# A change to a kernel

A Trainium2 kernel in Tile. Each change is traced through the code before it is run; then its result is given, and at the end why.

## The inputs

From the reference program:

~~~python
D_MODEL = 1024
BATCH = 1
SEQ = 1024
DEPTH = 1
GDN_HEADS = 4
GDN_DK = 128
GDN_DV = 128
GDN_CONV = 4
GDN_CHUNK = 64
NSA_HEADS = 8
NSA_KV_HEADS = 2
NSA_DH = 64
CMP_BLOCK = 32
CMP_STRIDE = 16
CMP_HIDDEN = 256
SEL_BLOCK = 64
SEL_TOPK = 16
SEL_Q_BLOCK = 64
WINDOW = 512
WIN_Q_BLOCK = 128
FORCE_SCORE = 1e9
D_FF = 2816
FFN_CONV = 3
DN_ALPHA = (2 * DEPTH) ** 0.25
DN_BETA = (8 * DEPTH) ** -0.25
LN_EPS = 1e-5
RMS_EPS = 1e-6
GDN_QK = GDN_HEADS * GDN_DK
GDN_VW = GDN_HEADS * GDN_DV
NSA_QW = NSA_HEADS * NSA_DH
NSA_KVW = NSA_KV_HEADS * NSA_DH
IN_SIZES = (GDN_QK, GDN_QK, GDN_VW, GDN_VW, GDN_HEADS, GDN_HEADS,
            NSA_QW, NSA_KVW, NSA_KVW, NSA_KVW, NSA_KVW, NSA_KVW, NSA_KVW, 3 * NSA_HEADS,
            2 * D_MODEL)
D_IN = sum(IN_SIZES)
IN_SPLIT = [int(v) for v in np.cumsum(IN_SIZES)[:-1]]
kernel_name = "hybrid_gdn_nsa_convffn_deepnorm"
~~~

The reference program's inputs, by name, type and shape:

~~~text
x: float32 [1, 1024, 1024]
w_in: float32 [1, 1024, 5408]
gdn_conv_w: float32 [1, 4, 1536]
gdn_a_log: float32 [1, 4]
gdn_dt_bias: float32 [1, 4]
gdn_norm_w: float32 [1, 128]
cmp_pos_k: float32 [1, 32, 64]
cmp_w1_k: float32 [1, 2048, 256]
cmp_w2_k: float32 [1, 256, 64]
cmp_pos_v: float32 [1, 32, 64]
cmp_w1_v: float32 [1, 2048, 256]
cmp_w2_v: float32 [1, 256, 64]
w_branch_gdn: float32 [1, 512, 1024]
w_branch_nsa: float32 [1, 512, 1024]
w_out: float32 [1, 1024, 1024]
ln1_g: float32 [1, 1024]
ln1_b: float32 [1, 1024]
w_up: float32 [1, 1024, 5632]
ffn_conv_w: float32 [1, 3, 5632]
w_down: float32 [1, 2816, 1024]
ln2_g: float32 [1, 1024]
ln2_b: float32 [1, 1024]
~~~

## The kernel

This version passes the check below. Parts that the changes do not touch are left out, as marked.

~~~python
import functools
import math
from contextlib import ExitStack
import concourse.bass as bass
import concourse.tile as tile
from concourse import mybir
from concourse.masks import make_identity
from concourse._compat import with_exitstack
F32 = mybir.dt.float32
F32R = mybir.dt.float32r
BF = mybir.dt.bfloat16
I32 = mybir.dt.int32
AF = mybir.ActivationFunctionType
OP = mybir.AluOpType
AX = mybir.AxisListType
T = 1024
D = 1024
NT = T // 128
KT = D // 128
NFF = 2816 // 128
MS = {mybir.EngineType.PE}
LNLAG = 3
CY = 12
CGB = 3
LF1, LF2 = (6, 7), (5, 6, 7)
WO2 = 1
Y0 = 4
WOS = [4, 5, 6, 7, 8, 9, 10, 11]
UNITS = [(t, g) for t in (1, 2, 3, 4, 5, 6, 7, 0) for g in range(2)]
PRE = [0.0, 0.04, 0.07, 0.1, 0.14, 0.2] + [0.72 + 0.05 * i for i in range(8)]
SCAN = [1.13 + 0.085 * i for i in range(8)] + [1.81, 1.86, 1.92]
def PLAN(z, M, QKV, F):
    return [[F(z, 1)] + M(3), QKV(1) + M(1), [F(z, 2)] + M(2), QKV(2) + M(1),
            [F(z, 3)] + M(2), QKV(3), M(3), M(3), M(1)]
HS = (slice(0, 512), slice(512, 1024))
ALPHA = 2.0 ** 0.25
BIG = 1e30
C_GQ, C_GK, C_GV, C_Z, C_BA, C_NQ = 0, 512, 1024, 1536, 2048, 2056
C_KC, C_VC, C_KS, C_VS, C_KW, C_VW, C_MIX = 2568, 2696, 2824, 2952, 3080, 3208, 3360
@with_exitstack
def hybrid_block_kernel(ctx: ExitStack, tc: tile.TileContext, x, w_in, gdn_conv_w, gdn_a_log,
                        gdn_dt_bias, gdn_norm_w, cmp_pos_k, cmp_w1_k, cmp_w2_k, cmp_pos_v,
                        cmp_w1_v, cmp_w2_v, w_branch_gdn, w_branch_nsa, w_out, ln1_g, ln1_b,
                        w_up, ffn_conv_w, w_down, ln2_g, ln2_b, out):
    nc = tc.nc
    PE, V, A, G = nc.tensor, nc.vector, nc.scalar, nc.gpsimd
    x2 = x[0]
    out2 = out[0]
    w_in, w_up, w_down, w_out = w_in[0], w_up[0], w_down[0], w_out[0]
    w_a, w_b = w_branch_gdn[0], w_branch_nsa[0]
    const = ctx.enter_context(tc.tile_pool(name="const", bufs=1))
    stream = ctx.enter_context(tc.tile_pool(name="stream", bufs=3))
    small = ctx.enter_context(tc.tile_pool(name="small", bufs=2))
    S6 = ctx.enter_context(tc.tile_pool(name="s6", bufs=6))
    psb = ctx.enter_context(tc.tile_pool(name="psb", bufs=2, space=bass.MemoryType.PSUM))
    pss = ctx.enter_context(tc.tile_pool(name="pss", bufs=4, space=bass.MemoryType.PSUM))
    dram = ctx.enter_context(tc.tile_pool(name="dram", bufs=1, space=bass.MemoryType.DRAM))
    def big():
        return psb.tile([128, 1024], F32, name="big", tag="big")
    def sm():
        return pss.tile([128, 512], F32, name="sm", tag="sm")
    def wtile():
        return stream.tile([128, 1024], F32, name="w", tag="w")
    def htile(tag):
        return stream.tile([128, 1024], F32R, name=tag, tag=tag)
    def split(w, n=1024):
        wh, wl = htile("wh"), htile("wl")
        A.activation(wh[:, :n], w[:, :n], AF.Copy)
        G.tensor_tensor(wl[:, :n], w[:, :n], wh[:, :n].bitcast(F32), op=OP.subtract)
        return wh, wl
    def load_cols(w, c0, nk, n=128):
        t = wtile()
        nc.sync.dma_start(t[:, :nk * n].rearrange("p (k c) -> p k c", c=n),
                          w.rearrange("(k p) c -> p k c", p=128)[:, :, c0:c0 + n])
        return t
    def mm(o, a, b, start=True, stop=True):
        PE.matmul(o, a, b, start=start, stop=stop, skip_group_check=True)
    ident = const.tile([128, 128], F32, name="ident")
    make_identity(nc, ident)
    identr = const.tile([128, 128], F32R, name="identr")
    V.tensor_copy(identr, ident)
    xT = {}
    for hf in range(2):
        for p in "hl":
            xT[p, hf] = S6.tile([128, KT, 512], F32R, name=f"xT{p}{hf}", tag="s")
    def row_bcast(src, n, name, pool=const, tag=None):
        t = pool.tile([128, n], F32, name=name, tag=tag or name)
        nc.sync.dma_start(t, bass.AP(tensor=src.tensor, offset=src.offset, ap=[[0, 128], [1, n]]))
        return t
    def asel(o, i, pattern, op, fill, base, cm):
        G.affine_select(out=o, in_=i, pattern=pattern, compare_op=op, fill=fill, base=base,
                        channel_multiplier=cm)
    ones = const.tile([128, 128], F32, name="ones")
    V.memset(ones, 1.0)
    gmask_cm = ctx.enter_context(ExitStack())
    gmask = gmask_cm.enter_context(tc.tile_pool(name="gmask", bufs=1))
    xin_cm = ctx.enter_context(ExitStack())
    xin = xin_cm.enter_context(tc.tile_pool(name="xin", bufs=1))
    zero = xin.tile([128, 128], F32, name="zero")
    V.memset(zero, 0.0)
    xi = [xin.tile([128, D], F32, name=f"x{tt}") for tt in range(NT)]
    vS = S6.tile([128, NT, 2, 4, 64], F32R, name="vS", tag="s")
    sp = gmask.tile([128, NT, 32], F32, name="sp")
    def load_x(tt):
        nc.sync.dma_start(xi[tt], x2[tt * 128:(tt + 1) * 128, :])
    for tt in range(2):
# ... lines 107 to 115 left out
        wh, wl = split(w, nk * 288)
        for k in range(nk):
            vw.append((wh[:, k * 288:(k + 1) * 288], wl[:, k * 288:(k + 1) * 288]))
    for tt in range(2, NT):
        load_x(tt)
    def turn_x(tt):
        ps = big()
        for k in range(KT):
            PE.transpose(ps[:, k * 128:(k + 1) * 128], xi[tt][:, k * 128:(k + 1) * 128], ident)
        psv = ps.rearrange("p (k c) -> p k c", k=KT)
        hf, o = tt // 4, (tt % 4) * 128
        A.activation(xT["h", hf][:, :, o:o + 128], psv, AF.Copy)
        V.tensor_tensor(xT["l", hf][:, :, o:o + 128], psv,
                        xT["h", hf][:, :, o:o + 128].bitcast(F32), op=OP.subtract)
    def v_group(tt):
        hf, o = tt // 4, (tt % 4) * 128
        ps = sm()[:, :288]
# ... lines 133 to 137 left out
        pv = ps[:, :256].rearrange("p (b g d) -> p b g d", b=2, g=2)
# ... lines 139 to 142 left out
    with tc.manual_schedule(engines=MS):
        turn_x(0)
        for tt in range(NT):
# ... lines 146 to 148 left out
    triu = gmask.tile([128, 128], F32, name="triu")
    asel(triu, ones, [[1, 128]], OP.is_ge, 0.0, 0, -1)
    mdt = gmask.tile([128, 128], BF, name="mdt")
    asel(mdt, zero[:, :128], [[1, 128]], OP.is_ge, -BIG, 0, -1)
    mds = gmask.tile([128, 128], BF, name="mds")
    asel(mds, zero[:, :128], [[-1, 128]], OP.is_ge, BIG, -1, 1)
    levm = {}
    for b in (16, 32, 64):
        m = gmask.tile([128, 128], BF, name=f"lev{b}")
# ... lines 158 to 164 left out
    eye = gmask.tile([32, 16, 16], F32, name="eye")
# ... lines 166 to 168 left out
    zimg = [dram.tile([4, 16512], F32, name=f"zimg{i}") for i in range(2)]
    aimg = [dram.tile([4, 16512], F32, name=f"aimg{i}") for i in range(2)]
    def full_image(img):
        return bass.AP(tensor=img.tensor, offset=img.offset, ap=[[128, 128], [16512, 4], [1, 128]])
    def diag_blocks(img):
        return bass.AP(tensor=img.tensor, offset=img.offset, ap=[[2064, 32], [128, 16], [1, 16]])
    zz = xin.tile([128, 512], F32, name="zz")
# ... lines 176 to 178 left out
    def chan_cols(src, taps, tiles, name):
        st = xin.tile([128, 1024], F32, name="st", tag="st", bufs=2)[:tiles, :taps * 128].rearrange("p (k c) -> p k c", k=taps)
        nc.sync.dma_start(st, src.rearrange("k (j p) -> j k p", p=128))
        o = const.tile([128, taps, tiles], F32, name=name)
        ps = sm()
        for k in range(taps):
            PE.transpose(ps[:, k * tiles:(k + 1) * tiles], st[:, k, :], ident[:tiles, :tiles])
        V.tensor_copy(o, ps[:, :taps * tiles].rearrange("p (k j) -> p k j", k=taps))
        return o
    gcw = chan_cols(gdn_conv_w[0], 4, 12, "gcw")
    fcw = chan_cols(ffn_conv_w[0], 3, 2 * NFF, "fcw")
    nrw = chan_cols(gdn_norm_w, 1, 1, "nrw")
    nwh = const.tile([128, 1], F32, name="nwh")
    V.tensor_scalar(nwh, nrw[:, 0, :], 0.5, None, op0=OP.mult)
    def pos_cols(src, name):
        st = xin.tile([128, 1024], F32, name="st", tag="st", bufs=2)[:32, :128].rearrange("l (u d) -> l u d", u=2)
        nc.sync.dma_start(st, bass.AP(tensor=src.tensor, offset=src.offset,
                                      ap=[[64, 32], [0, 2], [1, 64]]))
        ps = sm()
        PE.transpose(ps[:, :32], st.rearrange("l u d -> l (u d)"), ident[:32, :32])
        o = const.tile([128, 32], F32, name=name)
        V.tensor_copy(o, ps[:, :32])
        return o
    peT = {"k": pos_cols(cmp_pos_k, "pek"), "v": pos_cols(cmp_pos_v, "pev")}
    def ctile(name, shape):
        return const.tile([128] + shape, F32, name=name)
    gates = ctile("gates", [NT, 24])
    A.activation(gates, sp[:, :, 0:24], AF.Tanh, scale=0.5)
    V.tensor_scalar(gates, gates, 0.5, 0.5, op0=OP.mult, op1=OP.add)
    beta = ctile("beta", [NT, 4])
    A.activation(beta, sp[:, :, 24:28], AF.Tanh, scale=0.5)
    V.tensor_scalar(beta, beta, 0.5, 0.5, op0=OP.mult, op1=OP.add)
# ... lines 211 to 215 left out
    s1 = ctile("s1", [NT, 4])
    s2 = ctile("s2", [NT, 4])
    s3 = ctile("s3", [NT, 4])
    A.activation(s0, av, AF.Abs)
    A.activation(s0, s0, AF.Exp, scale=-1.0)
    V.tensor_scalar(s1, s0, 1.0, None, op0=OP.add)
# ... lines 222 to 224 left out
    V.tensor_tensor(s2, s2, s3, op=OP.mult)
    V.tensor_scalar(s1, s1, 1.0, None, op0=OP.is_equal)
    V.tensor_tensor(s2, s2, s1, op=OP.add)
    V.tensor_tensor(s2, s2, s0, op=OP.mult)
    V.tensor_scalar(av, av, 0.0, None, op0=OP.max)
    V.tensor_tensor(s2, s2, av, op=OP.add)
# ... lines 231 to 238 left out
    ps = sm()
# ... lines 240 to 242 left out
    ps = sm()
# ... lines 244 to 246 left out
    V.tensor_tensor(egd, plv, gc, op=OP.subtract)
    A.activation(egd, egd, AF.Exp)
    A.activation(egc, gc, AF.Exp)
    mhalf = const.tile([128, 1], F32, name="mhalf")
    V.memset(mhalf, -0.5)
    def rsqrt(o, i, n):
        G.tensor_tensor(o, i, mhalf.to_broadcast([128, n]), op=OP.pow)
    def half(ps, hf):
        return ps[hf] if isinstance(ps, tuple) else ps[:, HS[hf]]
    def chan_gen(ps, ws, xs):
        nk = len(ws)
        for hf in range(2):
# ... lines 259 to 264 left out
        for hf in range(2):
            for k in range(nk):
                mm(half(ps, hf), ws[k][1], xs["h", hf][:, k, :], False, k == nk - 1)
                yield
    def chan_mm(ps, ws, xs):
        for _ in chan_gen(ps, ws, xs):
            pass
    def ktiles(wh, wl, k0=0, k1=KT):
        return [(wh[:, k * 128:(k + 1) * 128], wl[:, k * 128:(k + 1) * 128]) for k in range(k0, k1)]
    def proj_gen(c0, use, halves=False):
        ws = ktiles(*split(load_cols(w_in, c0, KT)))
        ps = (sm(), sm()) if halves else big()
        yield from chan_gen(ps, ws, xT)
        use(ps)
    xin_cm.close()
    gA = S6.tile([128, 4, T], F32, name="gA", tag="s")
    sig = [dram.tile([128, T], F32, name=f"sig{j}") for j in range(16)]
    gd = tc.tile_pool(name="gdn", bufs=2)
    with gd as gp:
        def th_():
            return gp.tile([128, 512], F32, name="th", tag="th", bufs=3)
        def g5(tag, bufs=2):
            return gp.tile([128, 4, 128], F32, name=tag, tag=tag, bufs=bufs)
        def bc(col):
            return col[:, :, None].to_broadcast([128, 4, 128])
        def v4(ps):
            return ps.rearrange("p (c i) -> p c i", c=4)
        def z_gen(j):
            def use(ps):
                for hs in HS:
                    th = th_()
                    A.activation(th, ps[:, hs], AF.Tanh, scale=0.5)
                    V.scalar_tensor_tensor(gA[:, j, hs], th, 1.0, ps[:, hs], op0=OP.add, op1=OP.mult)
                    V.tensor_scalar(gA[:, j, hs], gA[:, j, hs], nwh, None, op0=OP.mult)
            return proj_gen(C_Z + j * 128, use)
        acts = {}
        def act_gen(i, h):
            j = 4 * i + h
            def use(ps):
                acc = gp.tile([128, T], F32, name="sil", tag="sil", bufs=4)
                for hs in HS:
                    A.activation(acc[:, hs], ps[:, hs], AF.Copy, scale=gcw[:, 3, j:j + 1])
                    for s in (1, 2, 3):
                        a, b = max(hs.start, s), hs.stop
                        V.scalar_tensor_tensor(acc[:, a:b], ps[:, a - s:b - s], gcw[:, 3 - s, j:j + 1],
                                               acc[:, a:b], op0=OP.mult, op1=OP.add)
                    th = th_()
                    A.activation(th, acc[:, hs], AF.Tanh, scale=0.5)
                    V.scalar_tensor_tensor(acc[:, hs], th, 1.0, acc[:, hs], op0=OP.add, op1=OP.mult)
                acts[i, h] = acc
            return proj_gen((C_GQ, C_GK, C_GV)[i] + h * 128, use)
        def mix_gen(j):
            def use(ps):
                for hs in HS:
                    th = th_()
                    A.activation(th, ps[:, hs], AF.Tanh, scale=0.5)
                    V.tensor_scalar(th, th, 0.5, 0.5, op0=OP.mult, op1=OP.add)
                    nc.sync.dma_start(sig[j][:, hs], th)
            return proj_gen(C_MIX + j * 128, use)
        csl = [slice(c * 128, (c + 1) * 128) for c in range(4)]
        def pre(h, hf, st):
# ... lines 326 to 328 left out
            ss = small.tile([128, 2, 4], F32, name="ss", tag="ss")
            rr = small.tile([128, 2, 4], F32, name="rr", tag="rr")
            sc = small.tile([128, 4, 4], F32, name="sc", tag="sc")
# ... lines 332 to 374 left out
            AB = gp.tile([32, 16, 16], F32, name="AB", tag="AB", bufs=1)
            nc.sync.dma_start(AB, diag_blocks(ai))
            XB = gp.tile([32, 16, 16], F32, name="XB", tag="XB", bufs=1)
            pr = gp.tile([32, 512], F32, name="pr", tag="pr", bufs=1)
            wb = gp.tile([32, 8, 8], F32, name="wb", tag="wb", bufs=1)
# ... lines 380 to 398 left out
            Z = g5("Z")
            nc.sync.dma_start(Z, full_image(zi))
            X = g5("X")
# ... lines 402 to 432 left out
            for b in (16, 32, 64):
# ... lines 434 to 436 left out
                Y = g5("Y", 1)
# ... lines 438 to 443 left out
                if b < 64:
                    X = g5("X")
# ... lines 446 to 461 left out
        def scan(h, hf, st):
            Z, vb, kc, qk, qd, kd, rr, rq2 = st[hf]
            S = st.get("S")
            o = sm()
            for c in range(4):
# ... lines 467 to 473 left out
                u = gp.tile([128, 128], F32, name="u", tag="u", bufs=2)
# ... lines 475 to 477 left out
                if not lastc:
                    mm(s_ps, kd[:, c, :], u)
                    Sn = gp.tile([128, 128], F32, name="S", tag="S", bufs=2)
# ... lines 481 to 488 left out
                if not lastc:
                    S = Sn
# ... lines 491 to 494 left out
            ms = small.tile([128, 2, 4], F32, name="ms", tag="ms")
# ... lines 496 to 510 left out
        F = functools.partial
        mixes = iter(range(16))
        def M(n):
            return [F(mix_gen, next(mixes)) for _ in range(n)]
        def QKV(h):
            return [F(act_gen, 1, h), F(act_gen, 0, h), F(act_gen, 2, h)]
        with tc.manual_schedule(engines=MS):
# ... lines 518 to 534 left out
                def chain(fills=fills):
                    for f in fills:
                        yield from f()
# ... lines 538 to 547 left out
    S2a = ctx.enter_context(tc.tile_pool(name="s2a", bufs=2))
    S2b_cm = ctx.enter_context(ExitStack())
    S2b = S2b_cm.enter_context(tc.tile_pool(name="s2b", bufs=2))
    cp_cm = ctx.enter_context(ExitStack())
    cp = cp_cm.enter_context(tc.tile_pool(name="cp", bufs=1))
    khc = cp.tile([128, 128], F32R, name="khc")
    klc = cp.tile([128, 128], F32R, name="klc")
    vC = cp.tile([64, 2, 2, 64], F32R, name="vC")
    qS = [S2a.tile([128, 4, T], F32R, name="qS0", tag="s")]
    def q_tile(m, halves=False):
        def use(ps):
            for e in range(2):
                hd = m * 2 + e
                a, b = slice(e * 64, e * 64 + 64), slice(64 - e * 64, 128 - e * 64)
                for hs, p in zip(HS, ps) if halves else ((slice(0, T), ps),):
                    q = qS[hd // 4][:, hd % 4, hs]
                    A.activation(q[a], p[a], AF.Copy, scale=0.125)
                    V.scalar_tensor_tensor(q[b], p[a], 0.125, q[a].bitcast(F32), op0=OP.mult, op1=OP.subtract)
        return proj_gen(C_NQ + m * 128, use, halves)
    def k_tile(b):
        def use(ps):
            for g in range(2):
                a, o = slice(g * 64, g * 64 + 64), slice(64 - g * 64, 128 - g * 64)
                kh, kl = kS[b][:, g, 0, :], kS[b][:, g, 1, :]
                A.activation(kh[a], ps[a], AF.Copy)
                A.activation(kh[o], ps[a], AF.Copy)
                V.tensor_tensor(kl[a], ps[a], kh[a].bitcast(F32), op=OP.subtract)
                V.tensor_copy(kl[o], kl[a].bitcast(F32))
        return proj_gen((C_KS, C_KW)[b], use)
    Cf = S2a.tile([128, 2, 2, 1024], F32, name="Cf", tag="s")
    def comp_a(kind, st):
        CT = S2b.tile([128, 2, 16, 128], F32R, name=f"C{kind}", tag="s")
        st["C"] = CT
        def use(ps):
            pe = peT[kind]
            for a in range(2):
                C = Cf[:, "kv".index(kind), a, :]
# ... lines 585 to 599 left out
    def comp_b(kind, w1, w2, st):
        w2s = cp.tile([128, 2, 64], F32, name="w2s", tag="w2s")
        nc.sync.dma_start(w2s, w2.rearrange("(k p) c -> p k c", p=128))
        hid = sm()[:, :256]
        CT = st["C"]
# ... lines 605 to 620 left out
        t = cp.tile([128, 256], F32, name="ht", tag="c1", bufs=3)
        A.activation(t, hid, AF.Square)
        V.tensor_scalar(t, t, 0.044715, 1.0, op0=OP.mult, op1=OP.add)
        V.tensor_tensor(t, hid, t, op=OP.mult)
        A.activation(t, t, AF.Tanh, scale=math.sqrt(2.0 / math.pi))
        V.scalar_tensor_tensor(t, t, 1.0, hid, op0=OP.add, op1=OP.mult)
        st["t"], st["w2"] = t, w2s
    def comp_c(kind, st):
        t, w2s = st["t"], st["w2"]
        tp = sm()[:, :256]
        for k in range(2):
            PE.transpose(tp[:, k * 128:(k + 1) * 128], t[:, k * 128:(k + 1) * 128], ident)
        hT = cp.tile([128, 256], F32, name="hTc", tag="c1", bufs=3)
        A.activation(hT, tp, AF.Copy, scale=0.5)
        for _ in range(CY):
# ... lines 636 to 655 left out
    def along(main, side, ratio=1):
        for _ in main:
            for _ in range(ratio):
                next(side, None)
        for _ in side:
            pass
    sk, sv = {}, {}
    kS = []
    with tc.manual_schedule(engines=MS):
# ... lines 665 to 667 left out
        def new_k():
            kS.append(S2b.tile([128, 2, 2, T], F32R, name=f"kS{len(kS)}", tag="s"))
        def new_q():
            qS.append(S2a.tile([128, 4, T], F32R, name="qS1", tag="s"))
# ... lines 672 to 681 left out
    am = stream.tile([128, 1024], F32R, name="am", tag="w")
# ... lines 683 to 689 left out
    oB = S6.tile([128, 4, T], F32, name="oB", tag="s")
    rot = [0]
    SCALE = "GGGA"
    def scale(p, r):
        e = SCALE[rot[0] % len(SCALE)]
        rot[0] += 1
        if e == "A":
            A.activation(p, p, AF.Copy, scale=r)
        elif e == "V":
            V.tensor_scalar(p, p, r, None, op0=OP.mult)
        else:
            G.tensor_tensor(p, p, r.to_broadcast([128, p.shape[1]]), op=OP.mult)
    def stats(t, g):
        st = small.tile([128, 3, 3, 4], F32, name="st", tag="st", bufs=3)
        return {"t": t, "g": g, "nm": st[:, 0], "su": st[:, 1], "rr": st[:, 2],
                "gt": gates[:, t, g * 12:g * 12 + 12].rearrange("p (r b) -> p b r", b=3)}
    def norm(s, b):
        V.reciprocal(s["rr"][:, b], s["su"][:, b])
        V.tensor_tensor(s["rr"][:, b], s["rr"][:, b], s["gt"][:, b], op=OP.mult)
    def score_steps(s, b):
        t, g = s["t"], s["g"]
        tq = slice(t * 128, t * 128 + 128)
        lo = max(0, t - 4) if b else 0
        n = (t + 1 - lo) * 128
        P = S6.tile([128, 4, T], F32, name=f"P{b}", tag="s")
# ... lines 715 to 734 left out
        def fin():
            norm(s, b + 1)
            rr = s["rr"][:, b + 1]
            for r in range(4):
                scale(P[:, r, :n], rr[:, r:r + 1])
        return [lambda r0=r0: heads(r0) for r0 in range(0, 4, m)] + [fin]
    def cmp_scores(s):
# ... lines 742 to 749 left out
        V.reduce_max(nm, csv, axis=AX.X, negate=True)
        V.tensor_scalar(nm, nm, 1e29, None, op0=OP.min)
        Pc = cp.tile([128, 4, 64], F32, name="Pc", tag="c1", bufs=3)
# ... lines 753 to 759 left out
    def pv_steps(s, b):
        t, g = s["t"], s["g"]
        def item(P, c0, n, vv, first, last):
            tp = sm()
            for r in range(4):
                PE.transpose(tp[:n, r * 128:(r + 1) * 128], P[:, r, c0:c0 + n], ident)
            ph, pl = htile("wh")[:n, :512], htile("wl")[:n, :512]
            A.activation(ph, tp[:n], AF.Copy)
            V.tensor_tensor(pl, tp[:n], ph.bitcast(F32), op=OP.subtract)
            def prod():
                if first:
                    s["o"] = sm()
                mm(s["o"], vv, ph, first, False)
                mm(s["o"], vv, pl, False, last)
                if last:
                    fin()
# ... lines 776 to 778 left out
        def fin():
            o = s["o"]
            m, e = slice(g * 64, g * 64 + 64), slice(64 - g * 64, 128 - g * 64)
            tmp = wtile()[m, :512]
            A.activation(tmp, o[e], AF.Copy)
            V.tensor_tensor(oB[m, :, t * 128:t * 128 + 128], o[m].rearrange("p (r q) -> p r q", r=4),
                            tmp.rearrange("p (r q) -> p r q", r=4), op=OP.add)
        P, lo = s[b]
# ... lines 787 to 793 left out
    def weave(a, b):
        na, nb = len(a), len(b)
        ib = 0
        for i, f in enumerate(a):
            f()
            while ib < nb and ib * na < (i + 1) * nb:
                b[ib]()
                ib += 1
        for f in b[ib:]:
            f()
    prev = None
    pend = []
    LAG = 2
    with tc.manual_schedule(engines=MS):
# ... lines 808 to 814 left out
        def half_split(src, nm_, pool, engines):
            hi = pool.tile([128, 4, T], F32R, name=f"o{nm_}h", tag="s")
            lo = pool.tile([128, 4, T], F32R, name=f"o{nm_}l", tag="s")
            for hf, hs in enumerate(HS):
                oT[nm_, "h", hf], oT[nm_, "l", hf] = hi[:, :, hs], lo[:, :, hs]
                for k in range(4):
                    if nm_ == "A" and k % 2:
                        V.tensor_copy(hi[:, k, hs], src[:, k, hs])
                    else:
                        A.activation(hi[:, k, hs], src[:, k, hs], AF.Copy)
                    engines[k % len(engines)].tensor_tensor(lo[:, k, hs], src[:, k, hs],
                                                            hi[:, k, hs].bitcast(F32), op=OP.subtract)
        def load_ab(j, get):
            jc = slice(j * 128, j * 128 + 128)
            wh, wl = htile("wh"), htile("wl")
# ... lines 830 to 841 left out
        def branch(j, i):
            ps = big()
            ws = ktiles(*wab[j], i * 4, i * 4 + 4)
            xs = {(p, hf): oT["AB"[i], p, hf] for p in "hl" for hf in range(2)}
            last = (i, j) == (1, KT - 1)
            t = wtile()
            nc.sync.dma_start(t, sig[i * 8 + j])
            sg[i, j] = t
            def use(hs):
                V.tensor_tensor(t[:, hs], ps[:, hs], t[:, hs], op=OP.mult)
                if i == 1:
                    a = sg[0, j]
                    V.tensor_tensor(a[:, hs], a[:, hs], t[:, hs], op=OP.add)
                    for hf in range(2):
                        if HS[hf].start < hs.start or HS[hf].stop > hs.stop:
                            continue
                        mh = mT["h", hf][:, j, :]
                        A.activation(mh, a[:, HS[hf]], AF.Copy)
                        (V if j >= KT - 2 else G).tensor_tensor(mT["l", hf][:, j, :], a[:, HS[hf]],
                                                                mh.bitcast(F32), op=OP.subtract)
            if last:
                for hf in range(2):
                    for k in range(4):
                        o = ps[:, HS[hf]]
                        mm(o, ws[k][0], xs["h", hf][:, k, :], k == 0, False)
                        mm(o, ws[k][0], xs["l", hf][:, k, :], False, False)
                        mm(o, ws[k][1], xs["h", hf][:, k, :], False, k == 3)
                        yield
                    use(HS[hf])
            elif (i, j) == (0, 0):
                for p, q in ((0, "h"), (1, "h"), (0, "l")):
                    for hf in range(2):
                        for k in range(4):
                            mm(ps[:, HS[hf]], ws[k][p], xs[q, hf][:, k, :], (p, q, k) == (0, "h", 0),
                               (p, q, k) == (0, "l", 3))
                            yield
                use(slice(0, T))
            else:
                yield from chan_gen(ps, ws, xs)
                use(slice(0, T))
        half_split(gA, "A", S2a, [V, G])
        load_ab(0, wtile)
        items = pv_steps(prev, 0) + pv_steps(prev, 1)
        y0 = branch(0, 0)
        for it in items:
            for _ in range(Y0):
                next(y0, None)
            it()
        for _ in range(Y0):
# ... lines 891 to 893 left out
        for _ in y0:
            pass
        half_split(oB, "B", S2b, [V, G])
        cp_cm.close()
        mT = {}
        for hf in range(2):
            for p in "hl":
                mT[p, hf] = S6.tile([128, KT, 512], F32R, name=f"mT{p}{hf}", tag="s")
        cg_cm = ctx.enter_context(ExitStack())
        cg = cg_cm.enter_context(tc.tile_pool(name="cg", bufs=CGB))
        wo = {}
        def load_out(nh, k, w):
            if k == 0:
                wo[nh] = [(S6, S2b)[nh].tile([128, KT, 512], F32R, name=f"wo{p}{nh}", tag="s") for p in "hl"]
            n = w.shape[1] // 512
            ks = slice(k, k + n)
            wv = w.rearrange("p (k c) -> p k c", k=n)
            nc.sync.dma_start(wv, w_out.rearrange("(k p) c -> p k c", p=128)[:, ks, HS[nh]])
            A.activation(wo[nh][0][:, ks, :], wv, AF.Copy)
            G.tensor_tensor(wo[nh][1][:, ks, :], wv, wo[nh][0][:, ks, :].bitcast(F32), op=OP.subtract)
        def cgt():
            return cg.tile([128, 512], F32, name="wab", tag="wab")
        for n, (j, i) in enumerate([(1, 0), (0, 1), (1, 1)] + [(j, i) for j in range(2, KT) for i in range(2)]):
            if i == 0:
                load_ab(j, cgt)
            if n in WOS:
                for e in range(WO2):
                    load_out(0, WOS.index(n) * WO2 + e, cgt())
            for _ in branch(j, i):
                pass
        cg_cm.close()
    def layer_norm(h, g, b, fast, done=lambda hs: None):
        bs = small.tile([128, 2, 6], F32, name="bs", tag="bs")
        for i, hs in enumerate(HS):
            V.bn_stats(bs[:, i, :], h[:, hs])
        ag = small.tile([128, 6], F32, name="ag", tag="ag")
        V.bn_aggr(ag[:, 0:2], bs)
        V.tensor_scalar(ag[:, 2:3], ag[:, 1:2], 1e-5, None, op0=OP.add)
        rsqrt(ag[:, 3:4], ag[:, 2:3], 1)
        if fast:
            V.scalar_tensor_tensor(h, h, ag[:, 0:1], g, op0=OP.subtract, op1=OP.mult)
            for hs in HS:
                V.scalar_tensor_tensor(h[:, hs], h[:, hs], ag[:, 3:4], b[:, hs], op0=OP.mult, op1=OP.add)
                done(hs)
        else:
            V.scalar_tensor_tensor(ag[:, 4:5], ag[:, 0:1], -1.0, ag[:, 3:4], op0=OP.mult, op1=OP.mult)
            A.activation(h, h, AF.Identity, scale=ag[:, 3:4], bias=ag[:, 4:5])
            G.tensor_tensor(h, h, g, op=OP.mult)
            V.tensor_tensor(h, h, b, op=OP.add)
            done(slice(0, D))
    hS = [S2a.tile([128, 4, D], F32, name=f"h{i}", tag="s") for i in range(2)]
    for tt in range(NT):
        nc.sync.dma_start(hS[tt // 4][:, tt % 4, :], x2[tt * 128:(tt + 1) * 128, :])
    l1g = row_bcast(ln1_g, D, "l1g", stream, "wh")
    l1b = row_bcast(ln1_b, D, "l1b", stream, "wl")
    hT = {}
    for nh, hs in enumerate(HS):
        if nh == 1:
            for k in range(0, KT, 2):
                load_out(nh, k, wtile())
        who, wlo = wo[nh]
        if nh == 1:
            for hf in range(2):
                for p in "hl":
                    hT[p, hf] = S6.tile([128, KT, 512], F32R, name=f"hT{p}{hf}", tag="s")
        def merge(tt):
            hf, o = tt // 4, (tt % 4) * 128
            ht = hS[hf][:, tt % 4, :]
            ps = sm()
            for k in range(KT):
                mh, ml = mT["h", hf][:, k, o:o + 128], mT["l", hf][:, k, o:o + 128]
                mm(ps, mh, who[:, k, :], k == 0, False)
                mm(ps, mh, wlo[:, k, :], False, False)
                mm(ps, ml, who[:, k, :], False, k == KT - 1)
            V.scalar_tensor_tensor(ht[:, hs], ht[:, hs], ALPHA, ps, op0=OP.mult, op1=OP.add)
        def turn(tt):
            hf, o = tt // 4, (tt % 4) * 128
            ht = hS[hf][:, tt % 4, :]
            for k4 in range(2):
                tp = sm()
                for k in range(4):
                    kk = k4 * 4 + k
                    PE.transpose(tp[:, k * 128:(k + 1) * 128], ht[:, kk * 128:(kk + 1) * 128], ident)
                tv = tp.rearrange("p (k c) -> p k c", k=4)
                hh = hT["h", hf][:, k4 * 4:k4 * 4 + 4, o:o + 128]
                A.activation(hh, tv, AF.Copy)
                V.tensor_tensor(hT["l", hf][:, k4 * 4:k4 * 4 + 4, o:o + 128], tv, hh.bitcast(F32), op=OP.subtract)
        with tc.manual_schedule(engines=MS):
            for tt in range(NT + LNLAG):
                if tt < NT:
                    merge(tt)
                    if nh == 1:
                        layer_norm(hS[tt // 4][:, tt % 4, :], l1g, l1b, tt in LF1)
                if nh == 1 and tt >= LNLAG:
                    turn(tt - LNLAG)
    S2b_cm.close()
    ff = ctx.enter_context(tc.tile_pool(name="ff", bufs=2))
    V.tensor_scalar(fcw[:, :, NFF:], fcw[:, :, NFF:], 0.5, None, op0=OP.mult)
    def up(j):
        wh, wl = split(load_cols(w_up, j * 128, KT))
        ps = big()
        chan_mm(ps, [(wh[:, k * 128:(k + 1) * 128], wl[:, k * 128:(k + 1) * 128]) for k in range(KT)], hT)
        acc = ff.tile([128, T], F32, name="acc", tag="acc", bufs=4)
        A.activation(acc, ps, AF.Copy, scale=fcw[:, 2, j:j + 1])
        for s in (1, 2):
            V.scalar_tensor_tensor(acc[:, s:], ps[:, :T - s], fcw[:, 2 - s, j:j + 1], acc[:, s:],
                                   op0=OP.mult, op1=OP.add)
        return acc
    def glu(f, gT):
        ag, av_ = up(f), up(NFF + f)
        for hs in HS:
            th = ff.tile([128, 512], F32, name="thf", tag="thf")
            A.activation(th, ag[:, hs], AF.Tanh, scale=0.5)
            V.scalar_tensor_tensor(ag[:, hs], th, 1.0, ag[:, hs], op0=OP.add, op1=OP.mult)
            V.tensor_tensor(ag[:, hs], ag[:, hs], av_[:, hs], op=OP.mult)
            A.activation(gT[:, 0, hs], ag[:, hs], AF.Copy)
            G.tensor_tensor(gT[:, 1, hs], ag[:, hs], gT[:, 0, hs].bitcast(F32), op=OP.subtract)
    def load_down(f, late):
        w = wtile()
        nc.sync.dma_start(w, w_down[f * 128:(f + 1) * 128, :])
        if late:
            return split(w)
        wh = ff.tile([128, D], F32R, name="wdh", tag="wdh")
        wl = ff.tile([128, D], F32R, name="wdl", tag="wdl")
        A.activation(wh, w, AF.Copy)
        G.tensor_tensor(wl, w, wh.bitcast(F32), op=OP.subtract)
        return wh, wl
    def down(items, first, last):
        n = len(items)
        for tt in range(NT):
            ht = hS[tt // 4][:, tt % 4, :]
            o = slice(tt * 128, tt * 128 + 128)
            for hs in HS:
                ps = sm()
                for i, (gT, (wh, wl)) in enumerate(items):
                    mm(ps, gT[:, 0, o], wh[:, hs], i == 0, False)
                    mm(ps, gT[:, 0, o], wl[:, hs], False, False)
                    mm(ps, gT[:, 1, o], wh[:, hs], False, i == n - 1)
                if first:
                    V.scalar_tensor_tensor(ht[:, hs], ht[:, hs], ALPHA, ps, op0=OP.mult, op1=OP.add)
                else:
                    V.tensor_tensor(ht[:, hs], ht[:, hs], ps, op=OP.add)
            if last:
                layer_norm(ht, l2[0], l2[1], tt in LF2,
                           lambda hs: nc.sync.dma_start(out2[tt * 128:(tt + 1) * 128, hs], ht[:, hs]))
    items = []
    NG = NFF // 2
    for f2 in range(NG):
        gT = S6.tile([128, 2, 2, T], F32R, name="gT", tag="s")
        last = f2 == NG - 1
        for i in range(2):
            f = f2 * 2 + i
            glu(f, gT[:, i])
            items.append((gT[:, i], load_down(f, last)))
        if last:
            l2 = []
            for n, src in (("l2g", ln2_g), ("l2b", ln2_b)):
                t = ff.tile([128, D], F32, name=n, tag="acc", bufs=4)
                nc.sync.dma_start(t, bass.AP(tensor=src.tensor, offset=src.offset, ap=[[0, 128], [1, D]]))
                l2.append(t)
        if f2 != NG - 2:
            down(items, f2 == 0, last)
            items = []
_INS = ["x", "w_in", "gdn_conv_w", "gdn_a_log", "gdn_dt_bias", "gdn_norm_w", "cmp_pos_k", "cmp_w1_k",
        "cmp_w2_k", "cmp_pos_v", "cmp_w1_v", "cmp_w2_v", "w_branch_gdn", "w_branch_nsa", "w_out",
        "ln1_g", "ln1_b", "w_up", "ffn_conv_w", "w_down", "ln2_g", "ln2_b"]
_OUTS = [((1, 1024, 1024), "float32")]
def kernel(**inputs):
# ... lines 1062 to 1068 left out
    for name in _INS:
        a = _np.ascontiguousarray(inputs[name])
        arrays[f"in_{name}_dram"] = a
        args.append(nc.dram_tensor(f"in_{name}_dram", a.shape, _mybir.dt.from_np(a.dtype), kind="ExternalInput").ap())
    for i, (shape, dtype) in enumerate(_OUTS):
        dt = _mybir.dt.from_np(_np.dtype(dtype))
        args.append(nc.dram_tensor(f"out_{i}_dram", shape, dt, kind="ExternalOutput").ap())
    with _tile.TileContext(nc, schedule_with_timeline_sim=True) as tc:
        hybrid_block_kernel(tc, *args)
    r = _run(nc, [arrays], core_ids=[0])
    return r.results[0]["out_0_dram"]
~~~

## The check

Each version is built for the chip and then run in the instruction-level simulator with its race detector on. The run must end, and the outputs must be finite and agree with the reference within bounds. A version can fail by a data race, a semaphore race, a deadlock, NaN or inf, wrong values, a read of memory that it has not written, or a refusal by the build. The simulator fills memory that was never written with NaN and refuses most reads of bytes that still belong to an earlier tile. Tile gives a tile its slot at its first write; tiles of one tag take their slots in the order in which the code first writes them, while other ready work may be reordered; a deadlock over slots is found when the kernel is built. The race detector takes semaphore waits and drains, with what follows from them, as order. Queue order serves between TensorE's matmuls and transposes, except in the row-tile case below; on another engine it does not order a compute instruction's write after an earlier compute instruction's read, whatever the distance. It also counts as data races, when nothing orders them, two engines on one PSUM bank and 32-partition quadrant, reads included; two matmuls from different row tiles of one tiling mode into one bank and quadrant; and two Pool instructions in which different Q7 cores both read or both write the same 16 partitions, the cores being counted from each operand's start partition. A wait on an engine's compute instruction covers its earlier compute instructions. Most reads of SBUF or PSUM bytes last written under another tensor's name are refused, padding included.

## Change 1, to the kernel above

~~~diff
--- before.py
+++ after.py
@@ -52,8 +52,9 @@
     stream = ctx.enter_context(tc.tile_pool(name="stream", bufs=3))
     small = ctx.enter_context(tc.tile_pool(name="small", bufs=2))
     S6 = ctx.enter_context(tc.tile_pool(name="s6", bufs=6))
-    psb = ctx.enter_context(tc.tile_pool(name="psb", bufs=2, space=bass.MemoryType.PSUM))
-    pss = ctx.enter_context(tc.tile_pool(name="pss", bufs=4, space=bass.MemoryType.PSUM))
+    ps_cm = ctx.enter_context(ExitStack())
+    psb = ps_cm.enter_context(tc.tile_pool(name="psb", bufs=2, space=bass.MemoryType.PSUM))
+    pss = ps_cm.enter_context(tc.tile_pool(name="pss", bufs=4, space=bass.MemoryType.PSUM))
     dram = ctx.enter_context(tc.tile_pool(name="dram", bufs=1, space=bass.MemoryType.DRAM))
     def big():
         return psb.tile([128, 1024], F32, name="big", tag="big")
@@ -922,6 +923,68 @@
             for _ in branch(j, i):
                 pass
         cg_cm.close()
+    ps_cm.close()
+    psq = ctx.enter_context(tc.tile_pool(name="psq", bufs=4, space=bass.MemoryType.PSUM, reuse_waits="tile"))
+    def pq():
+        return psq.tile([128, 1024], F32, name="pq", tag="pq")
+    hres = [dram.tile([128, D], F32, name=f"hres{tt}") for tt in range(NT)]
+    gdr = [dram.tile([128, T], F32, name=f"gdr{f}") for f in range(NFF)]
+    hS = [S2a.tile([128, 4, D], F32, name=f"h{i}", tag="s") for i in range(2)]
+    for tt in range(NT):
+        nc.sync.dma_start(hS[tt // 4][:, tt % 4, :], x2[tt * 128:(tt + 1) * 128, :])
+    l1g = row_bcast(ln1_g, D, "l1g", stream, "wh")
+    l1b = row_bcast(ln1_b, D, "l1b", stream, "wl")
+    V.tensor_scalar(fcw[:, :, NFF:], fcw[:, :, NFF:], 0.5, None, op0=OP.mult)
+    XB = {}
+    def xblock(n, pool):
+        XB[n] = pool.tile([128, 2, 4, 512], F32R, name=f"xb{n}", tag="s")
+    def merge(tt, nh):
+        hf, o = tt // 4, (tt % 4) * 128
+        hs = HS[nh]
+        ht = hS[hf][:, tt % 4, :]
+        who, wlo = wo[nh]
+        ps = pq()[:, :512]
+        for k in range(KT):
+            mh, ml = mT["h", hf][:, k, o:o + 128], mT["l", hf][:, k, o:o + 128]
+            mm(ps, mh, who[:, k, :], k == 0, False)
+            mm(ps, mh, wlo[:, k, :], False, False)
+            mm(ps, ml, who[:, k, :], False, k == KT - 1)
+        V.scalar_tensor_tensor(ht[:, hs], ht[:, hs], ALPHA, ps, op0=OP.mult, op1=OP.add)
+    def turned(tt):
+        ht = hS[tt // 4][:, tt % 4, :]
+        ps = pq()
+        for k in range(KT):
+            PE.transpose(ps[:, k * 128:(k + 1) * 128], ht[:, k * 128:(k + 1) * 128], ident)
+        return [ps[:, hs].rearrange("p (k c) -> p k c", k=4) for hs in HS]
+    def turn_first(tt):
+        o = slice(tt * 128, tt * 128 + 128)
+        for n, pv in zip((1, 2), turned(tt)):
+            hi, lo = XB[n][:, 0, :, o], XB[n][:, 1, :, o]
+            A.activation(hi, pv, AF.Copy)
+            V.tensor_tensor(lo, pv, hi.bitcast(F32), op=OP.subtract)
+    def turn_second(tt):
+        o = slice((tt - 4) * 128, (tt - 4) * 128 + 128)
+        p12, p22 = turned(tt)
+        def part(n, i):
+            return XB[n][:, i, :, o]
+        def tmp(tag):
+            return ff.tile([128, 512], F32, name="tb", tag=tag).rearrange("p (k c) -> p k c", k=4)
+        def halves(n, src, eng):
+            A.activation(part(n, 0), src, AF.Copy)
+            eng.tensor_tensor(part(n, 1), src, part(n, 0).bitcast(F32), op=OP.subtract)
+        t1, t2, t3, t4 = tmp("tb"), tmp("tb"), tmp("thf"), tmp("thf")
+        V.tensor_tensor(t1, p12, part(1, 0).bitcast(F32), op=OP.subtract)
+        V.tensor_tensor(t1, t1, part(1, 1).bitcast(F32), op=OP.subtract)
+        V.tensor_tensor(t2, p22, t1, op=OP.subtract)
+        halves(6, t2, V)
+        A.activation(t3, p12, AF.Copy)
+        V.tensor_tensor(t3, p22, t3, op=OP.subtract)
+        halves(3, p22, V)
+        halves(7, t3, G)
+        G.tensor_tensor(t4, part(2, 0).bitcast(F32), t2, op=OP.subtract)
+        G.tensor_tensor(t4, t4, part(2, 1).bitcast(F32), op=OP.add)
+        halves(5, t1, V)
+        halves(4, t4, G)
     def layer_norm(h, g, b, fast, done=lambda hs: None):
         bs = small.tile([128, 2, 6], F32, name="bs", tag="bs")
         for i, hs in enumerate(HS):
@@ -941,119 +1004,180 @@
             G.tensor_tensor(h, h, g, op=OP.mult)
             V.tensor_tensor(h, h, b, op=OP.add)
             done(slice(0, D))
-    hS = [S2a.tile([128, 4, D], F32, name=f"h{i}", tag="s") for i in range(2)]
-    for tt in range(NT):
-        nc.sync.dma_start(hS[tt // 4][:, tt % 4, :], x2[tt * 128:(tt + 1) * 128, :])
-    l1g = row_bcast(ln1_g, D, "l1g", stream, "wh")
-    l1b = row_bcast(ln1_b, D, "l1b", stream, "wl")
-    hT = {}
-    for nh, hs in enumerate(HS):
-        if nh == 1:
-            for k in range(0, KT, 2):
-                load_out(nh, k, wtile())
-        who, wlo = wo[nh]
-        if nh == 1:
-            for hf in range(2):
-                for p in "hl":
-                    hT[p, hf] = S6.tile([128, KT, 512], F32R, name=f"hT{p}{hf}", tag="s")
-        def merge(tt):
-            hf, o = tt // 4, (tt % 4) * 128
-            ht = hS[hf][:, tt % 4, :]
-            ps = sm()
-            for k in range(KT):
-                mh, ml = mT["h", hf][:, k, o:o + 128], mT["l", hf][:, k, o:o + 128]
-                mm(ps, mh, who[:, k, :], k == 0, False)
-                mm(ps, mh, wlo[:, k, :], False, False)
-                mm(ps, ml, who[:, k, :], False, k == KT - 1)
-            V.scalar_tensor_tensor(ht[:, hs], ht[:, hs], ALPHA, ps, op0=OP.mult, op1=OP.add)
-        def turn(tt):
-            hf, o = tt // 4, (tt % 4) * 128
-            ht = hS[hf][:, tt % 4, :]
-            for k4 in range(2):
-                tp = sm()
-                for k in range(4):
-                    kk = k4 * 4 + k
-                    PE.transpose(tp[:, k * 128:(k + 1) * 128], ht[:, kk * 128:(kk + 1) * 128], ident)
-                tv = tp.rearrange("p (k c) -> p k c", k=4)
-                hh = hT["h", hf][:, k4 * 4:k4 * 4 + 4, o:o + 128]
-                A.activation(hh, tv, AF.Copy)
-                V.tensor_tensor(hT["l", hf][:, k4 * 4:k4 * 4 + 4, o:o + 128], tv, hh.bitcast(F32), op=OP.subtract)
-        with tc.manual_schedule(engines=MS):
-            for tt in range(NT + LNLAG):
-                if tt < NT:
-                    merge(tt)
-                    if nh == 1:
-                        layer_norm(hS[tt // 4][:, tt % 4, :], l1g, l1b, tt in LF1)
-                if nh == 1 and tt >= LNLAG:
-                    turn(tt - LNLAG)
+    with tc.manual_schedule(engines=MS):
+        for tt in range(NT):
+            merge(tt, 0)
+        for k in range(0, KT, 2):
+            load_out(1, k, wtile())
+        for n in (1, 2):
+            xblock(n, S6)
+        for tt in range(NT):
+            merge(tt, 1)
+            layer_norm(hS[tt // 4][:, tt % 4, :], l1g, l1b, tt in LF1,
+                       lambda hs: nc.sync.dma_start(hres[tt][:, hs], hS[tt // 4][:, tt % 4, hs]))
+            if LNLAG <= tt < LNLAG + 4:
+                turn_first(tt - LNLAG)
     S2b_cm.close()
-    ff = ctx.enter_context(tc.tile_pool(name="ff", bufs=2))
-    V.tensor_scalar(fcw[:, :, NFF:], fcw[:, :, NFF:], 0.5, None, op0=OP.mult)
-    def up(j):
-        wh, wl = split(load_cols(w_up, j * 128, KT))
-        ps = big()
-        chan_mm(ps, [(wh[:, k * 128:(k + 1) * 128], wl[:, k * 128:(k + 1) * 128]) for k in range(KT)], hT)
-        acc = ff.tile([128, T], F32, name="acc", tag="acc", bufs=4)
-        A.activation(acc, ps, AF.Copy, scale=fcw[:, 2, j:j + 1])
-        for s in (1, 2):
-            V.scalar_tensor_tensor(acc[:, s:], ps[:, :T - s], fcw[:, 2 - s, j:j + 1], acc[:, s:],
-                                   op0=OP.mult, op1=OP.add)
-        return acc
-    def glu(f, gT):
-        ag, av_ = up(f), up(NFF + f)
-        for hs in HS:
-            th = ff.tile([128, 512], F32, name="thf", tag="thf")
-            A.activation(th, ag[:, hs], AF.Tanh, scale=0.5)
-            V.scalar_tensor_tensor(ag[:, hs], th, 1.0, ag[:, hs], op0=OP.add, op1=OP.mult)
-            V.tensor_tensor(ag[:, hs], ag[:, hs], av_[:, hs], op=OP.mult)
-            A.activation(gT[:, 0, hs], ag[:, hs], AF.Copy)
-            G.tensor_tensor(gT[:, 1, hs], ag[:, hs], gT[:, 0, hs].bitcast(F32), op=OP.subtract)
-    def load_down(f, late):
+    ff_cm = ctx.enter_context(ExitStack())
+    ff = ff_cm.enter_context(tc.tile_pool(name="ff", bufs=2))
+    RING = {1: "wh", 6: "ws", 2: "wl", 7: "ws", 5: "wh", 4: "wl", 3: "ws"}
+    def wblock(n, src, eng):
+        pool = ff if RING[n] == "ws" else stream
+        w = pool.tile([128, 2, 512], F32R, name="wb", tag=RING[n], bufs=4 if pool is ff else 3)
+        A.activation(w[:, 0], src, AF.Copy)
+        eng.tensor_tensor(w[:, 1], src, w[:, 0].bitcast(F32), op=OP.subtract)
+        return w
+    def prep(f):
+        w1, w2 = load_cols(w_up, f * 128, KT), load_cols(w_up, (NFF + f) * 128, KT)
+        a11, a12, a21, a22 = w1[:, HS[0]], w1[:, HS[1]], w2[:, HS[0]], w2[:, HS[1]]
+        def s(a, b, op, eng):
+            o = ff.tile([128, 512], F32, name="sr", tag="sr", bufs=3)
+            eng.tensor_tensor(o, a, b, op=op)
+            return o
+        W = {1: wblock(1, a11, G)}
+        s1 = s(a21, a22, OP.add, G)
+        s2 = s(s1, a11, OP.subtract, V)
+        W[6] = wblock(6, s2, G)
+        W[2] = wblock(2, a12, G)
+        s4 = s(a12, s2, OP.subtract, V)
+        W[5] = wblock(5, s1, G)
+        s3 = s(a11, a21, OP.subtract, V)
+        W[7] = wblock(7, s3, G)
+        W[4] = wblock(4, a22, G)
+        W[3] = wblock(3, s4, V)
+        return W
+    def product(o, w, n, first, last):
+        for k in range(4):
+            ks = slice(k * 128, k * 128 + 128)
+            mm(o, w[:, 0, ks], XB[n][:, 0, k, :], first and k == 0, False)
+            mm(o, w[:, 0, ks], XB[n][:, 1, k, :], False, False)
+        for k in range(4):
+            mm(o, w[:, 1, k * 128:k * 128 + 128], XB[n][:, 0, k, :], False, last and k == 3)
+    def tile_u():
+        return ff.tile([128, 512], F32, name="u", tag="u", bufs=4)
+    class Group:
+        def __init__(self, f):
+            self.f, self.W = f, prep(f)
+        def early(self):
+            self.lo = pq()
+            self.p1()
+        def p1(self):
+            product(self.lo[:, HS[0]], self.W[1], 1, True, False)
+            self.u1 = tile_u()
+            A.activation(self.u1, self.lo[:, HS[0]], AF.Copy)
+        def p2(self):
+            product(self.lo[:, HS[0]], self.W[2], 2, False, True)
+        def p6(self):
+            self.hi = pq()
+            b = self.hi[:, HS[1]]
+            product(b, self.W[6], 6, True, True)
+            self.u2 = tile_u()
+            V.tensor_tensor(self.u2, b, self.u1, op=OP.add)
+        def rest(self):
+            f, W, lo, hi = self.f, self.W, self.lo, self.hi
+            b, c, d = hi[:, HS[1]], hi[:, HS[0]], lo[:, HS[1]]
+            product(c, W[7], 7, True, False)
+            u3 = tile_u()
+            V.tensor_tensor(u3, c, self.u2, op=OP.add)
+            product(d, W[5], 5, True, False)
+            V.tensor_tensor(b, d, u3, op=OP.add)
+            product(c, W[4], 4, False, True)
+            V.tensor_tensor(c, c, self.u2, op=OP.add)
+            product(d, W[3], 3, False, True)
+            V.tensor_tensor(d, d, self.u2, op=OP.add)
+            ag, av_ = (accs[:, (f % 2) * 2 + i, :] for i in range(2))
+            for acc, ps, j in ((av_, hi, NFF + f), (ag, lo, f)):
+                A.activation(acc, ps, AF.Copy, scale=fcw[:, 2, j:j + 1])
+                for s in (1, 2):
+                    V.scalar_tensor_tensor(acc[:, s:], ps[:, :T - s], fcw[:, 2 - s, j:j + 1], acc[:, s:],
+                                           op0=OP.mult, op1=OP.add)
+            for hs in HS:
+                th = ff.tile([128, 512], F32, name="thf", tag="thf")
+                A.activation(th, ag[:, hs], AF.Tanh, scale=0.5)
+                V.scalar_tensor_tensor(ag[:, hs], th, 1.0, ag[:, hs], op0=OP.add, op1=OP.mult)
+                V.tensor_tensor(ag[:, hs], ag[:, hs], av_[:, hs], op=OP.mult)
+                nc.sync.dma_start(gdr[f][:, hs], ag[:, hs])
+    with tc.manual_schedule(engines=MS):
+        for n in (3, 5, 6, 7):
+            xblock(n, S6)
+        xblock(4, S2a)
+        g0, g1 = Group(0), Group(1)
+        g0.early()
+        turn_second(4)
+        g0.p2()
+        turn_second(5)
+        g1.early()
+        turn_second(6)
+        g1.p2()
+        turn_second(7)
+        accs = S2a.tile([128, 4, T], F32, name="accs", tag="s")
+        g0.p6()
+        cur = g1
+        g0.rest()
+        cur.p6()
+        for f in range(2, NFF + 1):
+            nxt = Group(f) if f < NFF else None
+            cur.rest()
+            if nxt:
+                nxt.early()
+                nxt.p6()
+                nxt.p2()
+            cur = nxt
+    ff_cm.close()
+    fd = ctx.enter_context(tc.tile_pool(name="fd", bufs=2))
+    hR = []
+    for th in range(2):
+        t = S2a.tile([128, 4, D], F32, name=f"hr{th}", tag="s")
+        for i in range(4):
+            nc.sync.dma_start(t[:, i, :], hres[th * 4 + i])
+        hR.append(t)
+    l2 = []
+    for n, src in (("l2g", ln2_g), ("l2b", ln2_b)):
+        t = fd.tile([128, D], F32, name=n, tag=n, bufs=1)
+        nc.sync.dma_start(t, bass.AP(tensor=src.tensor, offset=src.offset, ap=[[0, 128], [1, D]]))
+        l2.append(t)
+    wd = {}
+    def down_load(th, f):
+        if f % 2 == 0:
+            wd["pair"] = S6.tile([128, 2, 2, D], F32R, name="wd", tag="s")
         w = wtile()
         nc.sync.dma_start(w, w_down[f * 128:(f + 1) * 128, :])
-        if late:
-            return split(w)
-        wh = ff.tile([128, D], F32R, name="wdh", tag="wdh")
-        wl = ff.tile([128, D], F32R, name="wdl", tag="wdl")
-        A.activation(wh, w, AF.Copy)
-        G.tensor_tensor(wl, w, wh.bitcast(F32), op=OP.subtract)
-        return wh, wl
-    def down(items, first, last):
-        n = len(items)
-        for tt in range(NT):
-            ht = hS[tt // 4][:, tt % 4, :]
-            o = slice(tt * 128, tt * 128 + 128)
-            for hs in HS:
-                ps = sm()
-                for i, (gT, (wh, wl)) in enumerate(items):
-                    mm(ps, gT[:, 0, o], wh[:, hs], i == 0, False)
-                    mm(ps, gT[:, 0, o], wl[:, hs], False, False)
-                    mm(ps, gT[:, 1, o], wh[:, hs], False, i == n - 1)
-                if first:
-                    V.scalar_tensor_tensor(ht[:, hs], ht[:, hs], ALPHA, ps, op0=OP.mult, op1=OP.add)
-                else:
-                    V.tensor_tensor(ht[:, hs], ht[:, hs], ps, op=OP.add)
-            if last:
-                layer_norm(ht, l2[0], l2[1], tt in LF2,
-                           lambda hs: nc.sync.dma_start(out2[tt * 128:(tt + 1) * 128, hs], ht[:, hs]))
-    items = []
-    NG = NFF // 2
-    for f2 in range(NG):
-        gT = S6.tile([128, 2, 2, T], F32R, name="gT", tag="s")
-        last = f2 == NG - 1
-        for i in range(2):
-            f = f2 * 2 + i
-            glu(f, gT[:, i])
-            items.append((gT[:, i], load_down(f, last)))
-        if last:
-            l2 = []
-            for n, src in (("l2g", ln2_g), ("l2b", ln2_b)):
-                t = ff.tile([128, D], F32, name=n, tag="acc", bufs=4)
-                nc.sync.dma_start(t, bass.AP(tensor=src.tensor, offset=src.offset, ap=[[0, 128], [1, D]]))
-                l2.append(t)
-        if f2 != NG - 2:
-            down(items, f2 == 0, last)
-            items = []
+        o = wd["pair"][:, f % 2]
+        A.activation(o[:, 0], w, AF.Copy)
+        G.tensor_tensor(o[:, 1], w, o[:, 0].bitcast(F32), op=OP.subtract)
+        r = fd.tile([128, 512], F32, name="gr", tag="gr", bufs=4)
+        nc.sync.dma_start(r, gdr[f][:, HS[th]])
+        if f % 5 < 3:
+            g = stream.tile([128, 2, 512], F32R, name="gs", tag=("wh", "wl")[f % 2])
+        else:
+            g = fd.tile([128, 2, 512], F32R, name="gs", tag="gs", bufs=4)
+        A.activation(g[:, 0], r, AF.Copy)
+        V.tensor_tensor(g[:, 1], r, g[:, 0].bitcast(F32), op=OP.subtract)
+        return g, o
+    def down_mm(ps, tt, f, gw):
+        g, w = gw
+        o = slice(tt * 128, tt * 128 + 128)
+        for hs in HS:
+            mm(ps[:, hs], g[:, 0, o], w[:, 0, hs], f == 0, False)
+            mm(ps[:, hs], g[:, 0, o], w[:, 1, hs], False, False)
+            mm(ps[:, hs], g[:, 1, o], w[:, 0, hs], False, f == NFF - 1)
+    KL = 6
+    with tc.manual_schedule(engines=MS):
+        for th in range(2):
+            ps = [pq() for _ in range(4)]
+            for f in range(NFF - KL):
+                gw = down_load(th, f)
+                for tt in range(4):
+                    down_mm(ps[tt], tt, f, gw)
+            late = [(f, down_load(th, f)) for f in range(NFF - KL, NFF)]
+            for tt in range(4):
+                for f, gw in late:
+                    down_mm(ps[tt], tt, f, gw)
+                ht = hR[th][:, tt, :]
+                V.scalar_tensor_tensor(ht, ht, ALPHA, ps[tt], op0=OP.mult, op1=OP.add)
+                t0 = (th * 4 + tt) * 128
+                layer_norm(ht, l2[0], l2[1], th == 1 and tt > 0,
+                           lambda hs: nc.sync.dma_start(out2[t0:t0 + 128, hs], ht[:, hs]))
 _INS = ["x", "w_in", "gdn_conv_w", "gdn_a_log", "gdn_dt_bias", "gdn_norm_w", "cmp_pos_k", "cmp_w1_k",
         "cmp_w2_k", "cmp_pos_v", "cmp_w1_v", "cmp_w2_v", "w_branch_gdn", "w_branch_nsa", "w_out",
         "ln1_g", "ln1_b", "w_up", "ffn_conv_w", "w_down", "ln2_g", "ln2_b"]
~~~

### Trace

1. The hunks in order.
 - `psb` and `pss` move under `ps_cm`.
 - After the branches `ps_cm.close()` runs and `psq` opens with 4 tiles of [128,1024] F32. DRAM tiles `hres` and `gdr` are added. The `hS`, `l1g` and `l1b` loads and the `fcw` halving move up.
 - `merge`, `turned`, `turn_first` and `turn_second` fill `XB[1..7]`, in S6 and, for block 4, S2a.
 - `up`, `glu` and the old `down` are replaced by `prep`, `product` and `Group`, a seven-product scheme using `ff` tags tb, thf, ws, sr and u.
 - A new down phase uses pool `fd`, `hR` in S2a, `wd` pairs in S6 and four PSUM accumulators.

2. PSUM space. The old pools hold 2×2 + 4×1 = 8 banks. `psq` holds 4×2 = 8 banks, opened after both old pools close. Each `mm` writes at most 512 columns, one bank. The space fits. The meaning of `reuse_waits="tile"` is not stated by the code; it stays an open risk.

3. SBUF space for `ff`. Is it larger than what was free?
 - tb 2×2048 = 4096; thf 4096; ws 4×4096 = 16384; sr 3×2048 = 6144; u 4×2048 = 8192. The total is 38912 bytes.
 - The passing code held S2b (2×16384 = 32768) and `cg` (3×2048 = 6144) on top of the same pools, which is 38912 bytes.
 - The two are equal, so `ff` fits after `S2b_cm.close()`.
 - `fd` takes l2g and l2b 8192, gr 8192 and gs 16384, so 32768. It fits.

4. S6 slots in the merge phase. mT takes four slots and wo0 takes two. `XB[1]` and `XB[2]` are first written in `turn_first(0)` at tt=3, after all `merge(tt, 0)`, so wo0's two slots are free. wo1 sits in S2b. `XB[6]`, `XB[3]`, `XB[7]`, `XB[5]` are first written in `turn_second(4)`, after `merge(7, 1)` released the four mT tiles. Six slots serve six blocks.

5. S2a slots. hS0 and hS1 fill both. `XB[4]` needs hS0, whose last readers are the `hres` stores and `turn_first(3)` at tt=6; both precede it. `accs` needs hS1, last read by `turned(7)`, and is first written in `g0.rest()`, later. hr0 and hr1 follow when `XB[4]` and `accs` are released. No cycle.

6. Are the X blocks complete when read? `LNLAG <= tt < LNLAG + 4` gives tt = 3..6, so turn_first covers 0..3 and columns 0..511. `turn_second` uses `(tt - 4) * 128` for 4..7, again 0..511. PE order puts `g0.p1`, `g0.p2` and `g1.p2` on blocks 1 and 2 only; `g0.p6` comes after `turn_second(7)`. All bytes are written before use.

7. PSUM slot order. First writes are lo0, turned(4), turned(5), lo1, turned(6), turned(7), hi0, hi1. turned(6) takes turned(4)'s slot once its V and A readers end. Those need tb and thf, two slots each for t1,t2 and t3,t4, all released by the same call's own consumers. hi0 and hi1 take turned(6) and turned(7). In the middle, f=10: lo10 and hi10 reuse lo8 and hi8, evacuated in `rest` of 8, which PE order places before. At f=22 `nxt` is None and only `rest` of 21 runs.

8. Weight rings, a possible deadlock.
 - `wh`: g0.W1, g0.W5, g1.W1, then g1.W5 waits for g0.W1, released by `g0.p1`. That needs only W1 and XB1.
 - `wl`: g1.W4 waits for `g0.p2`, which precedes anything needing g1.W4.
 - `ws`, 4 slots: g0 6,7,3, then g1.6; g1.7 waits for g0.W6 (`g0.p6`), and g1.3 for g0.W7 (`g0.rest`). Neither depends on g1.7 or g1.3.
 - `sr`, 3 slots: s1, s2, s4, and s3 after s2 or s1 is released. s2's readers are W6 and s4, s1's include W5. None needs s3.
 - w, 3 slots: two per group; the next group's second waits for an earlier release, which follows from the rings above.
 - u, 4 slots: g0.u1, g1.u1, g0.u2, g0.u3; g1.u2 takes g0.u1, already consumed by g0.u2.
 The rings turn.

9. The algebra. A rows are gate and value, B = x.
 - s1=a21+a22, s2=s1−a11, s3=a11−a21, s4=a12−s2.
 - t1=b12−b11 (hi and lo both subtracted), t2=b22−t1, t3=b22−b12, t4=b21−t2, the hi and lo parts both used.
 - lo first half: P1+P2 = C11.
 - b = P5 + u3, with u3 = P7+P1+P6, so C22.
 - c = P7 + P4 + u2, where t4 is the negated usual term, so C21.
 - d = P5 + P3 + u2 = C12.
 W5 pairs s1 with t1, W7 pairs s3 with t3, W3 pairs s4 with b22, W4 pairs a22 with t4. `lo` is gate and `hi` is value over tokens 0..1023, matching `((av_, hi, NFF + f), (ag, lo, f))`. All correct.

10. Accumulation bits. Does a partial read or a V write spoil a chain? The Trainium skill's page "PSUM — Partial Sum Buffer" allows a synchronised read in the middle of a group. It also says V and A writes leave the bits alone and first_mm clears one whole bank. P1 then P2 share lo bank 0 with only an A read between. P7 then P4 share c; only the u3 read lies between. P5 then P3 share d, only a read between. V writes b, c and d after the last matmul there. No first_mm from another product enters those banks meanwhile, since each lies in its own bank.

11. Legality. `V.tensor_tensor(b, d, u3, ...)`, `(c, c, u2)`, `(t2, p22, t1)` and `(t3, p22, t3)` each have one PSUM input and fp32 output. G operations in `halves(7, ...)`, `halves(4, ...)`, t4 and `wblock` take SBUF only. Every matmul operand is F32R, written as F32R by A, V or G. Engine waits on the same bank, as between A's u1 read and `p2`, come from tile tracking, which works by bank within a tensor.

12. Closures. The `lambda hs` in the merge loop and the last loop are called inside `layer_norm`, so tt and t0 are current. `ff` and `accs` are bound before `turn_second` and `rest` run. `XB` in `pre` is a separate local.

13. DRAM. `hres[tt]` gets both halves or `slice(0, D)`; `gdr[f]` gets both HS for f=0..21. The reads into `hR` and `gr` use the same names and follow as tracked dependencies.

14. Down phase. f=0..15 run directly, f=16..21 are held. Late g tiles: 16 wh, 17 wl, 18 and 19 fd, 20 wh, 21 wl, so at most two per ring. Late weights are three pairs of six slots. Each accumulator bank starts at f == 0 and stops at f == 21; interleaved tt use different tiles. th=1 takes new `pq` slots after the V read of `ps[tt]`. ALPHA times the post-norm residual is added once, as before.

15. Weighing. No step ends in a failure. Some lines of earlier phases are left out (load_ab, item, comp_*), but they precede the change. The riskiest access is the first `psq` write over banks of the closed pools under `reuse_waits="tile"`. The SBUF equality in step 3 and the ring order in step 8 close the space and deadlock suspicions; rounding from the extra sums stays at fp32 scale. The forecast is a pass.

Verdict before the run: it passes the check (chance of passing: 77 in 100).

### Result

The version passed the check. It also gave the right result on a Trainium2 chip.

## Why change 1 passed

A near version deadlocked:

~~~text
DeadlockException: Deadlock detected!
Tile tb_9800 (needed by I-9807, InstActivation from kernel.py::980) is waiting for a slot of tag 'tb' (without tag= or offset=, a tile's tag is its name) of pool 'ff' (bufs=2); all of that tag's slots are held by tb_9798, tb_9799.
Tile wb_10062 (needed by I-10063, InstActivation from kernel.py::1027) is waiting for a slot of tag 'wl' of pool 'stream' (bufs=3); all of that tag's slots are held by wb_9735, wb_9755, wb_9768.
[cut]
~~~

From that version to this one:

~~~diff
--- before.py
+++ after.py
@@ -968,10 +968,10 @@
         def part(n, i):
             return XB[n][:, i, :, o]
-        def tmp():
-            return ff.tile([128, 512], F32, name="tb", tag="tb").rearrange("p (k c) -> p k c", k=4)
+        def tmp(tag):
+            return ff.tile([128, 512], F32, name="tb", tag=tag).rearrange("p (k c) -> p k c", k=4)
         def halves(n, src, eng):
             A.activation(part(n, 0), src, AF.Copy)
             eng.tensor_tensor(part(n, 1), src, part(n, 0).bitcast(F32), op=OP.subtract)
-        t1, t2, t3, t4 = tmp(), tmp(), tmp(), tmp()
+        t1, t2, t3, t4 = tmp("tb"), tmp("tb"), tmp("thf"), tmp("thf")
         V.tensor_tensor(t1, p12, part(1, 0).bitcast(F32), op=OP.subtract)
         V.tensor_tensor(t1, t1, part(1, 1).bitcast(F32), op=OP.subtract)
@@ -1083,5 +1083,5 @@
             V.tensor_tensor(b, d, u3, op=OP.add)
             product(c, W[4], 4, False, True)
-            V.tensor_tensor(c, c, u3, op=OP.add)
+            V.tensor_tensor(c, c, self.u2, op=OP.add)
             product(d, W[3], 3, False, True)
             V.tensor_tensor(d, d, self.u2, op=OP.add)
~~~

The place where it could most easily have broken is the scratch in `turn_second`. The line that holds is `t1, t2, t3, t4 = tmp("tb"), tmp("tb"), tmp("thf"), tmp("thf")`: four tiles over two tags of two slots.

In the near version all four had tag `tb` with bufs=2. The message's waiting tile, `tb_9800`, is needed by an InstActivation, which fits `A.activation(t3, p12, AF.Copy)`. The holders `tb_9798` and `tb_9799` fit t1 and t2.

- t2's last reader writes t4, which queues behind t3.
- t1's last reader is in `halves(5, t1, V)`. In the first call this first writes `XB[5]`, which queues in the S6 tag behind `XB[7]`, and `halves(7, t3, G)` needs t3.

So neither slot can be freed. The rule is that a tag's tiles are first written in code order and a slot is freed only after its last reader. The write order comes from the check's statement; that a slot stays held until its last reader fits the held slots in the message. That the S6 order closes the t1 side is likely, since the message does not print it.

The `wl` wait is likely downstream. The other differing line, `V.tensor_tensor(c, c, u3, op=OP.add)`, would count P7 twice. The near version never ran, so its values are not run.

The trace in hindsight. Step 7 decided it: "tb and thf, two slots each for t1,t2 and t3,t4, all released by the same call's own consumers". That is true of the code, but it does not show the cycle a single tag would make, through t4 and through the first write of `XB[5]`. Step 9 correctly gives c as P7 + P4 + u2. Step 15 ranked `reuse_waits="tile"` as the riskiest access, while the near version broke on the scratch tiles; step 2's doubt about that argument is settled for this use by the check and the chip run. The byte sums 38912 and 32768 recount correctly. No verdict rested on left-out lines.

To carry over. When several scratch tiles in a helper share one tag, count those alive at once against bufs. For each holder's last reader, check whether it needs a later tile of that tag, directly or through the first-write order of another tag.
